# Attention with relative bias, gated feed-forward layers and a recurrent layer

A Trainium2 kernel in Tile, and a series of changes to it. Each change is traced through the code, then its result is given.

Weights arrive in three rotating `raw` buffers; `pump` cuts them into units, and `split` turns each into a hi copy on ScalarE and a lo remainder on VectorE, so that TensorE multiplies in three passes. In `attention`, `local` heads run as generators put in `sides` and advanced by `tick`, while `chain` forms the strided heads' queries and keys with seven block products in place of eight; `token_sums` prepares the token-side sums `T`. Work postponed with `later` runs a counted number of slots afterwards. The tags `g`, `raw`, `ps` and `x_sb` each share a fixed number of slots, and the framework orders every access by tracked dependencies.

## The inputs

The reference program's inputs, by name, type and shape:

~~~text
x: float32 [1, 512, 1024]
norm_mix_pre: float32 [2, 1024]
norm_mix_post: float32 [2, 1024]
norm_ffn_pre: float32 [2, 1024]
norm_ffn_post: float32 [2, 1024]
rel_bias: float32 [32, 24]
attn_w_qkv: float32 [1, 1024, 9216]
attn_w_o: float32 [1, 1024, 1024]
lru_w_in: float32 [1, 1024, 2048]
lru_conv_w: float32 [1, 4, 1024]
lru_conv_b: float32 [1, 1024]
lru_ga_w: float32 [1, 4, 256, 256]
lru_ga_b: float32 [1, 4, 256]
lru_gx_w: float32 [1, 4, 256, 256]
lru_gx_b: float32 [1, 4, 256]
lru_lambda: float32 [1, 1024]
lru_w_out: float32 [1, 1024, 1024]
ffn_w_up: float32 [2, 1024, 6144]
ffn_conv_w: float32 [2, 3, 6144]
ffn_conv_b: float32 [2, 6144]
ffn_w_down: float32 [2, 3072, 1024]
~~~

## The kernel

This version passes the check below. Parts that the changes do not touch are left out, as marked.

~~~python
import math
from contextlib import ExitStack
import numpy as np
import concourse.bass as bass
import concourse.tile as tile
from concourse import mybir
from concourse.masks import make_identity
from concourse._compat import with_exitstack
F32 = mybir.dt.float32
F32R = mybir.dt.float32r
I32 = mybir.dt.int32
AF = mybir.ActivationFunctionType
ALU = mybir.AluOpType
AX = mybir.AxisListType
P = 128
S = 512
D = 1024
KD = D // P
HEADS = 8
HD = 128
D_FF = 3 * D
EPS = 1e-6
NEG = -1e30
BUCKETS = 32
MAX_DISTANCE = 2048
SCALE = HD**-0.5
TOE = 384
HALVES = 16
RAW_BUFS = 3
GEN_BUFS = 29
TOE_BUFS = 2
CP_PAD = 8
WARM = 5
SEVEN = range(3, 11)
AT = {5: 0, 1: 3, 3: 4, 2: 8, 6: 9, 7: 14, 4: 20}
CYCLE = 15
QUAD = {1: 0, 5: 2, 2: 3, 6: 4, 3: 6, 7: 8, 4: 12}
APART, ROUND = 7, 44
QUARTERS = (28, 30, 31, 32, 34, 35, 36, 37, 38, 39, 40, 41, 42, 43, 45, 49)
HALF = ("s1", "w11", "w12", "a22", "s2", "s3", "s4")
SHORT_ORDER = [
    ([0, 1], [0, 1, 2]), ([0], [3]), ([2, 3], [0]), ([1], [3]), ([2, 3], [1]), ([2], [2, 3]), ([3], [2, 3]),
]
def _bucket(dist):
    max_exact = BUCKETS // 2
    d = np.maximum(dist, 1).astype(np.float64)
    large = max_exact + (
        np.log(d / max_exact) / np.log(MAX_DISTANCE / max_exact) * (BUCKETS - max_exact)
    ).astype(np.int32)
    large = np.minimum(large, BUCKETS - 1)
    return np.where(dist < max_exact, dist, large).astype(np.int32)
def _runs(g):
# ... lines 53 to 55 left out
    while i < n:
# ... lines 57 to 59 left out
        if k == i + 1:
            while k < n and b[k] == b[k - 1] + 1 and (k + 1 == n or b[k + 1] != b[k]):
                k += 1
            runs.append((at + i * step, step, k - i, int(b[i]), True))
        else:
            runs.append((at + i * step, step, k - i, int(b[i]), False))
        i = k
    return runs
# ... lines 68 to 93 left out
):
    nc = tc.nc
    ctx.enter_context(tc.manual_schedule())
    cp = ctx.enter_context(tc.tile_pool(name="cp", bufs=1))
    twice = cp.tile([P, CP_PAD], F32, tag="pad", name="pad")
    htp = ctx.enter_context(tc.tile_pool(name="htp", bufs=1))
    wp = ctx.enter_context(tc.tile_pool(name="wp", bufs=HALVES))
    gp = ctx.enter_context(tc.tile_pool(name="gp", bufs=GEN_BUFS))
    sp = ctx.enter_context(tc.tile_pool(name="sp", bufs=8))
    pp = ctx.enter_context(tc.tile_pool(name="pp", bufs=8, space=bass.MemoryType.PSUM))
    dp = ctx.enter_context(tc.tile_pool(name="dp", bufs=1, space=bass.MemoryType.DRAM))
    uid = [0]
    def nm(s):
        uid[0] += 1
        return f"{s}{uid[0]}"
    def gen(dt=F32, s="g"):
        return gp.tile([P, 512], dt, tag="g", name=nm(s))
    def psum(s="ps"):
        return pp.tile([P, 512], F32, tag="ps", name=nm(s))
    def small(cols, s="s"):
        return sp.tile([P, cols], F32, tag=f"s{cols}", name=nm(s))
    mm = nc.tensor.matmul
    ident = cp.tile([P, P], F32, tag="ident", name="ident")
    make_identity(nc, ident)
    X = [cp.tile([P, 4, D], F32, tag="x_sb", name="x_sb")]
    def gain(src, layer, eng=nc.gpsimd):
        g = cp.tile([P, D], F32, tag="gain", name=nm("gain"), bufs=2)
        row = src[layer]
        eng.dma_start(g, bass.AP(tensor=row.tensor, offset=row.offset, ap=[[0, P], [1, D]]))
        return g
    def split(hi, lo, raw):
        nc.scalar.activation(hi, raw, AF.Copy)
        nc.vector.tensor_tensor(lo, raw, hi.bitcast(F32), op=ALU.subtract)
    plan = []
    state = {"dma": 0, "cv": 0, "used": 0, "live": 0, "next": 0, "hold": False, "even": False}
    raws, units, pieces = {}, {}, []
    sides, first_w, first_y, one = [], [], [], []
    def parts_of(kind, raw):
        if kind == "feat":
            return [raw[:, :, m * P : (m + 1) * P] for m in range(2)]
        if kind == "value":
            return [raw[:, 2 * i : 2 * i + 2, :] for i in range(2)]
        if kind == "rows":
            return [raw[:, i : i + 1, :] for i in range(2)]
        return [raw]
    def plain(i, j, raw, last):
        kind = plan[i][0]
        if kind == "rows":
            cuts = [raw[:, :, n : n + 512] for n in (0, 512)]
        else:
            h = raw.shape[1] // 2
            cuts = [raw[:, :h], raw[:, h:]]
        return (i, j), lambda: cuts, last
    def blocks(i):
        raw = raws[i]
        return {
            n: raw[:, 4 * k : 4 * k + 4, m * P : m * P + P]
            for n, m, k in (("w11", 0, 0), ("w12", 0, 1), ("s1", 1, 0), ("a22", 1, 1))
        }
    def add_rows(to, src):
        nc.gpsimd.dma_start(to, src, accum_op=ALU.add)
    def ahead(i):
        assert i < state["dma"]
        add_rows(blocks(i)["s1"], plan[i][3][0][0][:, 4:8, P:256])
    def stream(i0, n):
        items = []
        for c in range(n):
            i = i0 + 2 * c
            def across(i=i):
                x = blocks(i)
                nc.vector.tensor_tensor(x["s1"], x["s1"], x["w11"], op=ALU.add)
            def upper(i=i):
                x = blocks(i)
                nc.vector.tensor_tensor(x["w12"], x["w12"], x["s1"], op=ALU.add)
                add_rows(x["w11"], plan[i][3][0][0][:, 0:4, P:256])
            def value(m, i=i + 1):
                raw = lambda: parts_of("feat", raws[i])[m]
                return (i, m), lambda: [raw()[:, :4], raw()[:, 4:]], m == 1
            for at, item in (
                (-6, (None, lambda i=i: ahead(i))), (0, ("s1", "s1")), (0.1, (None, across)), (1, ("w12", "w12")),
                (2, ("w11", "w11")), (2.1, (None, upper)), (3, value(0)), (5, ("a22", "a22")), (7, ("s4", "w12")),
                (8, ("s2", "s1")), (11, ("s3", "w11")), (12, value(1)),
            ):
                if c or at >= 0:
                    if isinstance(item[0], str):
                        item = ((i, item[0]), lambda i=i, h=item[1]: [blocks(i)[h]], item[0] == "s3")
                    items.append((CYCLE * c + at, item))
        return [item for _, item in sorted(items, key=lambda x: x[0])]
    def strided_stream(i0):
        items = []
        for r in range(4):
            for c in range(4):
                i, o = i0 + 6 * r + c, ROUND * r + APART * c
                def first(i=i):
                    x = blocks(i)
                    nc.vector.tensor_tensor(x["s1"], x["s1"], x["a22"], op=ALU.add)
                def second(i=i):
                    x = blocks(i)
                    nc.vector.tensor_tensor(x["s1"], x["s1"], x["w11"], op=ALU.add)
                    add_rows(x["w11"], plan[i][3][0][0][:, 0:4, P:256])
                def fourth(i=i):
                    x = blocks(i)
                    nc.vector.tensor_tensor(x["w12"], x["w12"], x["s1"], op=ALU.add)
                for at, item in (
                    (0, ("w11", "w11")), (0.1, (None, first)), (2, ("s1", "s1")), (2.1, (None, second)),
                    (3, ("w12", "w12")), (4, ("s2", "s1")), (4.1, (None, fourth)), (6, ("s4", "w12")),
                    (10.5, ("s3", "w11")), (12, ("a22", "a22")),
                ):
                    if isinstance(item[0], str):
                        item = ((i, item[0]), lambda i=i, h=item[1]: [blocks(i)[h]], item[0] == "a22")
                    items.append((o + at, item))
            for u in range(4):
                i = i0 + 6 * r + 4 + u // 2
                def cuts(i=i, m=u % 2):
                    raw = parts_of("value", raws[i])[m]
                    return [raw[:, :1], raw[:, 1:]]
                items.append((ROUND * r + QUARTERS[u], ((i, u % 2), cuts, u % 2 == 1)))
        return [item for _, item in sorted(items, key=lambda x: x[0])]
    def refill():
        i = state["cv"]
        if i >= state["dma"]:
            return
        if plan[i][0] == "quad":
            pieces.extend(strided_stream(i))
            state["cv"] += 24
            return
        if plan[i][0] == "seven":
            n = 1
            while plan[i + 2 * n][0] == "seven":
                n += 1
            pieces.extend(stream(i, n))
            state["cv"] += 2 * n
        else:
            if plan[i + 1 : i + 2] and plan[i + 1][0] == "seven":
                pieces.append((None, lambda: ahead(i + 1)))
            parts = parts_of(plan[i][0], raws[i])
            pieces.extend(plain(i, j, r, j == len(parts) - 1) for j, r in enumerate(parts))
            state["cv"] += 1
    def pump(limit=2):
        for _ in range(limit):
            if not pieces:
                refill()
            while pieces and pieces[0][0] is None:
                pieces.pop(0)[1]()
            if not pieces or pieces[0][0][0] >= state["dma"]:
                continue
            if state["live"] + 2 - (pieces[0][0][1] in HALF) <= HALVES:
                key, cuts, last = pieces.pop(0)
                cuts = cuts()
                his, los = [], []
                for n, raw in enumerate(cuts):
                    hi, lo = (
                        wp.tile([P] + list(raw.shape[1:]), F32R, tag=t, name=nm("w" + t)) for t in ("hi", "lo")
# ... lines 247 to 250 left out
                units[key] = (his, los)
                state["live"] += len(cuts)
                state["used"] += last
                while pieces and pieces[0][0] is None:
                    pieces.pop(0)[1]()
            while state["dma"] < len(plan) and state["dma"] - state["used"] < RAW_BUFS:
                load()
    def load():
        i = state["dma"]
        kind, kd, cols, srcs = plan[i][:4]
        raw = wp.tile([P, kd, cols], F32, tag="raw", name=nm("raw"), bufs=RAW_BUFS)
        at = 0
        for src, n in srcs:
            nc.sync.dma_start(raw[:, :, at : at + n] if kind == "value" else raw[:, at : at + n, :], src)
            at += n
        raws[i] = raw
        state["dma"] += 1
    def chunk():
        i = state["next"]
        state["next"] += 1
        return i
    def take(i, j):
        while (i, j) not in units:
            before = state["live"]
            pump(1)
            assert before != state["live"], (i, j, state)
        return units[i, j]
    def done(n=2):
        state["live"] -= n
    def side(steps, delay=1):
        sides.append([delay, steps])
    due = []
    def later(n, f):
        due.append([n, f])
    def slot(emit, length=1):
        emit()
        for d in list(due):
            d[0] -= 1
            if d[0] < 0:
                due.remove(d)
                d[1]()
        tick(length)
    def fine():
        return 0.25 if state["even"] else 0
    def tick(length=1):
# ... lines 296 to 304 left out
    def drain():
        while sides:
            tick()
    def w_cols(w, c0, normed=False, kind="feat"):
        if normed:
            srcs = [(w[i * 512 : (i + 1) * 512, c0 : c0 + 256].rearrange("(p k) c -> p k c", k=4), 4) for i in range(2)]
        else:
            srcs = [(w[:, c0 : c0 + 256].rearrange("(k p) c -> p k c", p=P), KD)]
        plan.append((kind, KD, 256, srcs))
    def w_value(w, *cuts):
        for i in range(2):
            rows = w[i * 512 : (i + 1) * 512, :]
            plan.append(("value", 4, 512, [(rows[:, c0 : c0 + n].rearrange("(p k) c -> p k c", k=4), n) for c0, n in cuts]))
    def w_rows(w, r0):
        plan.append(("rows", 2, D, [(w[r0 : r0 + 256, :].rearrange("(k p) c -> p k c", p=P), 2)]))
    PASSES = [(0, 0), (0, 1), (1, 0)]
    def mm3(dst, l, r, start, stop):
        for n, (a, b) in enumerate(PASSES):
            mm(dst, l[a], r[b], start=start and n == 0, stop=stop and n == 2)
# ... lines 324 to 338 left out
    def root_table():
        one = small(1)
        nc.scalar.activation(one, ident[:, 0:1], AF.Sqrt)
    def halves(ap):
        return [ap[:, 0:512], ap[:, 512:1024]]
    def new_hT():
        return tuple(htp.tile([P, KD, S], F32R, tag=f"hT{i}", name=nm(f"hT{i}")) for i in range(2))
    def turned(*parts):
        n = sum(src.shape[1] for src in parts) // P
        T = gen(s="T")[:, : n * P]
        at = 0
        for src in parts:
            m = src.shape[1] // P
            nc.vector.transpose(
                T.rearrange("p (c n j) -> p c n j", c=4, j=32)[:, :, at : at + m],
                src.rearrange("p (n c j) -> p c n j", c=4, j=32),
            )
            at += m
        d = dp.tile([P, n * P], F32, name=nm("turned"))
        nc.gpsimd.dma_start(d, T)
        return d
    def fetched(d, n=4):
        t = gen(s="ft")[:, : n * P]
        for c in range(4):
            nc.gpsimd.dma_start(
                t[32 * c : 32 * c + 32].rearrange("j (b x) -> j b x", b=4),
                d.rearrange("(b j) (c x) -> c j b x", j=32, c=4)[c],
            )
        return t.rearrange("p (b n i) -> p n b i", b=4, i=32)
    def prenorm(t, hT, g, wait):
        xh, gh = halves(X[0][:, t, :]), halves(g)
        xs = [gen(s="xs") for _ in range(2)]
        def gained(i):
            nc.vector.tensor_tensor(xs[i], xh[i], gh[i], op=ALU.mult)
# ... lines 373 to 375 left out
        if t:
            yield wait
            transposed(t, xs, hT)
            return
# ... lines 380 to 416 left out
    def first_turned(t, i):
        T = gen(s="T")
        nc.vector.transpose(
            T.rearrange("p (k b c) -> p b k c", k=4, b=4), x_blocks[t, i].rearrange("p (b j k) -> p b k j", b=4, k=4)
        )
        return T
    def first_squares(i):
        for t in range(4):
            junk = gen(s="junk")
            nc.scalar.activation(
                junk, X[0][:, t, i * 512 : i * 512 + 512], AF.Square, accum_out=first_ss[i][:, t : t + 1]
            )
    def first_roots():
        v, q = small(4), small(4)
        y = cp.tile([P, 8], F32, tag="first_y", name="first_y")[:, 0:4]
# ... lines 432 to 438 left out
        row = dp.tile([4, P], F32, name="yrow")
# ... lines 440 to 442 left out
    def root_rows():
        nc.vector.tensor_copy(
            roots[:, 512:D].rearrange("p (r u) -> p r u", r=4), roots[:, 0:512].rearrange("p (u r) -> p r u", r=4)
        )
# ... lines 447 to 450 left out
        def gained(i):
            nc.vector.tensor_tensor(u[i], parts[i], g[:, at[i]], op=ALU.mult)
# ... lines 453 to 458 left out
    def norms(t, banks, post_g, pre_g, hT):
        state["hold"] = t >= 2
        postnorm(t, banks, post_g, hT is None)
        if hT is not None:
            yield from prenorm(t, hT, pre_g, 3 if t == 3 else 4)
        if t == 3:
            state["hold"] = False
# ... lines 466 to 474 left out
    def feat_tiles(n, hT, sink, halves=False):
        if halves:
            ids = [chunk() for _ in range(n)]
            W = {}
# ... lines 479 to 493 left out
    def feat_tile(i, m, hT, sink):
        ps = psum()
        feat(take(i, m), hT, ps, 0, S)
        done()
        rest = sink(ps)
        tick()
        if rest:
            rest()
    def rows_proj(nchunks, act, order, post, pre, eng=nc.gpsimd):
        A = {}
        seq = []
        for _, cs in order:
            seq += [k for c in cs for k in (2 * c, 2 * c + 1) if k not in seq]
        def prep(n):
            for k in seq[:n]:
                if k not in A:
                    A[k] = act(k)
        def run():
            return rows_run(nchunks, A, prep, seq, order, post, pre, eng)
        return prep, run
# ... lines 514 to 558 left out
    def act_split(srcs):
        def f(k):
            hi, lo = gen(F32R, "ahi"), gen(F32R, "alo")
            split(hi, lo, srcs[k])
            return hi, lo
        return f
    def column_rows(parts):
        st = gen(s="st")
        at = 0
        for src, c in parts:
            nc.sync.dma_start(st[at : at + c, :P], src)
            at += c
        return st, at
    def columns(st, n):
        ps = psum("cols")
        nc.tensor.transpose(ps[:, :n], st[:n, :P], ident[:n, :n])
        res = cp.tile([P, n], F32, tag=f"cols{n}", name=nm("cols"), bufs=4 if n == 96 else 1)
        nc.vector.tensor_copy(res, ps[:, :n])
        return res
    ffn_cols, lru_cols = {}, []
    def feature_columns():
# ... lines 580 to 596 left out
        c8 = cp.tile([P, 8], F32, tag="c8", name="c8")
# ... lines 598 to 616 left out
    def ffn(layer, hT, post, pre):
# ... lines 618 to 629 left out
        def begin(b, ps, j):
            m = b % 2
            u = conv(ps, 24 * (b // 2) + 2 * j + m)
            if b < 2:
                gv.append(u)
                return lambda: nc.scalar.activation(u, u, AF.Gelu_apprx_tanh)
            g = gv[2 * j + m]
            return lambda: nc.vector.tensor_tensor(g, g, u, op=ALU.mult)
        def sink(b, ps, j):
            begin(b, ps, j)()
        def tiles(j, i, bs):
            for b in bs:
                feat_tile(i, b % 2, hT, lambda ps: begin(b, ps, j))
# ... lines 643 to 645 left out
        T = []
        for j in range(SEVEN[0]):
            if j == 1:
                side(token_sums(hT, T))
            if j == 0:
                feat_tiles(2, hT, lambda b, ps: sink(b, ps, j), True)
                continue
            tiles(j, chunk(), (0, 1))
            i = chunk()
            tiles(j, i, (2, 3) if j < SEVEN[0] - 1 else (2,))
        i = seven(hT, T, begin, i)
        x_back()
        prep(3)
        for j in range(SEVEN[-1] + 1, 12):
# ... lines 660 to 663 left out
    def x_back():
        X[0] = cp.tile([P, 4, D], F32, tag="x_sb", name=nm("x_sb"))
        nc.gpsimd.dma_start(X[0], kept.pop())
    def token_sums(hT, T, first=False):
        if first:
            x_src = x[0].rearrange("(t p) d -> p t d", p=P)
        else:
            assert len(sides) == 1
            x_src = dp.tile([P, 4, D], F32, name=nm("x_kept"))
            nc.gpsimd.dma_start(x_src, X[0])
        kept.append(x_src)
        homes = cp.tile([P, 4, D], F32R, tag="x_sb", name=nm("T"))
        homes = [homes[:, n] for n in range(4)]
        homes += [cp.tile([P, D], F32R, tag="gain", name=nm("T"), bufs=2) for _ in range(1 if first else 2)]
        homes = [[h[:, 0:512], h[:, 512:1024]] for h in homes]
        if first:
            homes += [[gen(F32R, "T") for _ in range(2)]]
            homes += [[wp.tile([P, 512], F32R, tag=t, name=nm("T")) for _ in range(2)] for t in ("hi", "lo")]
            state["live"] += 2
        else:
            homes += [[gen(F32R, "T") for _ in range(2)] for _ in range(2)]
        homes = [[h.rearrange("p (k t) -> p k t", k=2) for h in hs] for hs in homes]
        yield 1
        def both(k0, n):
            o = gen(s="B").rearrange("p (k t) -> p k t", k=2)
            hi, lo = (h[:, k0 : k0 + 2, n * 256 : n * 256 + 256] for h in hT)
            tt(o, hi.bitcast(F32), lo.bitcast(F32), op=ALU.add)
            return o
        tt = nc.vector.tensor_tensor
        def negative(o, a, b):
            nc.vector.scalar_tensor_tensor(o, a, -1.0, b, op0=ALU.mult, op1=ALU.subtract)
        def whole(k0, n):
            return [both(k0 + 2 * k, n) for k in range(2)]
        def parted(n, b):
            for k in range(2):
                split(homes[2 * n][k], homes[2 * n + 1][k], b[k])
        b11, b12 = whole(0, 0), whole(0, 1)
        yield 1
        for k in range(2):
            tt(b11[k], b11[k], b12[k], op=ALU.subtract)
        parted(0, b11)
        yield 1
        b22 = whole(4, 1)
        for k in range(2):
            if first:
                tt(b12[k], b22[k], b12[k], op=ALU.subtract)
                negative(b22[k], b11[k], b22[k])
            else:
                tt(b12[k], b12[k], b22[k], op=ALU.subtract)
                tt(b22[k], b22[k], b11[k], op=ALU.add)
        yield 1
        parted(1, b22)
        T.extend([homes[2 * n], homes[2 * n + 1]] for n in range(4))
        yield 1 if first else 8
        parted(2, b12)
        yield 1 if first else 3
        b21 = whole(4, 0)
        yield 1
        for k in range(2):
            if first:
                negative(b21[k], b22[k], b21[k])
            else:
                tt(b21[k], b21[k], b22[k], op=ALU.subtract)
        yield 1
        parted(3, b21)
    LEFT = {5: ("s1", 1), 1: ("w11", 0), 3: ("s4", 1), 2: ("w12", 0), 6: ("s2", 1), 7: ("s3", 1), 4: ("a22", 1)}
    def rights(hT, T):
        def block(kr, n):
            return lambda h, k: hT[h][:, 4 * kr + k, n * 256 : n * 256 + 256]
        def turn(n):
            return lambda h, k: T[n][h][k // 2][:, k % 2]
        return {
            1: block(0, 0), 2: block(1, 0), 3: block(1, 1), 5: turn(0), 6: turn(1), 7: turn(2), 4: turn(3),
        }
    def quarters(i, m, hT, finish):
        ps = []
        def quarter(n):
            W = take(i, m)
            if not n:
                ps.append(psum())
            for k in (2 * n, 2 * n + 1):
                mm3(ps[0], [w[k // 4][:, k % 4, :] for w in W], [h[:, k, :] for h in hT], k == 0, k == KD - 1)
            if n % 2:
                done(1)
            if n == 3:
                later(1, lambda: finish(ps[0]))
        return [lambda n=n: quarter(n) for n in range(4)]
    def seven(hT, T, begin, before):
        right = rights(hT, T)
        def finish(b, ps, j):
            f = begin(b, ps, j)
            later(1, f)
        def chain(j, b0):
# ... lines 757 to 759 left out
            def step(n):
                name, b = LEFT[n]
                W = take(i, name)
# ... lines 763 to 766 left out
                p5, z = t[0][:, 0:256], t[0][:, 256:512]
                a = y[0][:, 0:256] if 0 in y else None
                c = y[1][:, 0:256]
                for k in range(4):
                    for q, (wa, ha) in enumerate(PASSES):
                        mm(
                            y[b][:, 0:256], W[wa][0][:, k, :], right[n](ha, k), start=n in (1, 5) and k == q == 0,
                            stop=k == 3 and q == 2, skip_group_check=True,
                        )
                done(1)
                if n == 5:
                    later(1, lambda: nc.scalar.activation(p5, c, AF.Copy))
                elif n == 3:
                    def seed():
                        nc.scalar.activation(z, c, AF.Copy)
                        nc.scalar.activation(c, a, AF.Copy, scale=-1.0)
                    later(1, seed)
                elif n == 6:
# ... lines 785 to 791 left out
        def fillers(i, m, j, b):
            return quarters(i, m, hT, lambda ps: finish(b, ps, j))
# ... lines 794 to 815 left out
    def attention(hT, post, pre):
        rowv = [dp.tile([8, TOE], F32, name=f"rowv{g}") for g in range(3)]
        def biases():
            rb = cp.tile([8, 3, BUCKETS], F32, tag="rb", name="rb")
# ... lines 820 to 831 left out
        def toeplitz(dst, g, h, n):
            o = rowv[g].offset + h * TOE + 257 - n
            nc.gpsimd.dma_start(dst, bass.AP(tensor=rowv[g].tensor, offset=o, ap=[[1, P], [1, n]]))
        tables = {}
        def table(strided, h, take=True):
            if (strided, h) not in tables:
                T = gp.tile([P, 256], F32, tag="toe", name=nm("toe"), bufs=TOE_BUFS)
                for i in range(1 + strided):
                    n = 256 >> strided
                    toeplitz(T[:, i * n : i * n + n], i + strided, h, n)
                tables[strided, h] = T
            return tables.pop((strided, h)) if take else None
        vrows = []
        st0 = cp.tile([P, 4, 2, 8], F32, tag="st0", name="st0")
        o0 = []
        def qk(ps, scale, permute):
            o = gen(s="qk")
            dst = o.rearrange("p (r u) -> p r u", r=4) if permute else o
            src = ps.rearrange("p (u r) -> p r u", r=4) if permute else ps
            row = roots[:, 512:D].rearrange("p (r u) -> p r u", r=4) if permute else roots[:, 0:512]
            if scale is not None:
                nc.vector.scalar_tensor_tensor(dst, src, scale, row, op0=ALU.mult, op1=ALU.mult)
            else:
                nc.vector.tensor_tensor(dst, src, row, op=ALU.mult)
            return o
        def first_values(vs):
            ids = [chunk(), chunk()]
            banks = [psum("v") for _ in range(4)]
            def product(t, u, which=range(6)):
                W = take(ids[u // 2], u % 2)
# ... lines 862 to 887 left out
            T = [first_turned(t, 1) for t in (2, 3)]
# ... lines 889 to 907 left out
            for t in range(4):
                local_value(vs, t, banks[t])
        def local_value(vs, t, bank):
            y = first_y[0][:, t : t + 1]
            if t == 3:
# ... lines 913 to 919 left out
        def products(bank, t, u, W):
            for k in (2 * u, 2 * u + 1):
                for a, b in PASSES:
# ... lines 923 to 928 left out
                    )
        def values(vs):
            ids = [chunk(), chunk()]
            for t in range(4):
                bank = psum("v")
                for u in range(4):
                    products(bank, t, u, take(ids[u // 2], u % 2))
                    if t == 3 and u % 2:
                        done(4)
                local_value(vs, t, bank)
                tick()
        def value_quarters(vs, prep):
            vd = dp.tile([S, 512], F32, name=f"vrows{len(vrows)}")
            vrows.append(vd)
            ids = [chunk(), chunk()]
            banks = {}
            def quarter(t, u):
                if not u:
                    banks[t] = psum("v")
                products(banks[t], t, u, take(ids[u // 2], u % 2))
                if t == 3:
                    done(2)
                if u == 3:
                    later(1, lambda: evict(t))
            def evict(t):
                o = gen(s="v")
                nc.scalar.activation(o, banks[t], AF.Copy, scale=first_y[0][:, t : t + 1])
                nc.sync.dma_start(vd[t * P : (t + 1) * P, :], o)
                if t == 3:
                    by_residue(vd, vs)
                elif t == 1 and prep:
                    prep(2)
            return [lambda t=t, u=u: quarter(t, u) for t in range(4) for u in range(4)]
        def chain(right, out, scale):
            i = chunk()
            y, t = {}, []
            def step(n):
                W = take(i, LEFT[n][0])
# ... lines 967 to 970 left out
                for k in range(4):
                    for q, (wa, ha) in enumerate(PASSES):
                        mm(
                            dst, W[wa][0][:, k, :], right[n](ha, k), start=n in (1, 5) and k == q == 0,
                            stop=k == 3 and q == 2, skip_group_check=True,
                        )
                done(1)
                if n == 1:
                    t.extend(gen(s="part") for _ in range(2))
                if n in (1, 5, 6):
                    to = {1: t[0][:, 0:256], 6: t[0][:, 256:512], 5: t[1][:, 0:256]}[n]
                    later(1, lambda: nc.scalar.activation(to, dst, AF.Copy))
                elif n == 3:
                    def upper():
                        nc.vector.tensor_tensor(t[0], y[0], t[0], op=ALU.add)
                        out[0] = qk(t[0], scale, True)
                    later(1, upper)
                elif n == 7:
                    later(1, lambda: nc.vector.tensor_tensor(y[1][:, 256:512], dst, t[1][:, 0:256], op=ALU.add))
                elif n == 4:
                    def lower():
                        out[1] = qk(y[1], -1.0 if scale is None else -scale, True)
                    later(1, lower)
            return lambda n: lambda: step(n)
        def by_residue(vd, vs):
            for r in range(4):
                o = gen(s="vp")
                nc.sync.dma_start(o, vd.rearrange("(u r) c -> r u c", r=4)[r])
                vs.append(o)
        def qk_sink(q, k):
            def f(b, ps):
                (q if b < 2 else k).append(qk(ps, SCALE if b < 2 else None, False))
            return f
        def vtile(vs, t, part):
            return vs[t][:, part * P : (part + 1) * P]
        def scores(dst, ps, bias, mx):
            nc.vector.tensor_tensor_reduce(
                dst, ps, bias[:, ::-1], scale=1.0, scalar=3 * NEG, op0=ALU.add, op1=ALU.max, accum_out=mx
            )
        def local(h, hh, q, k, v):
            T = table(0, h)
            L = [gen(s="L") for _ in range(2)]
            Sp = [psum("S") for _ in range(2)]
            mx = small(4)
            for a in range(4):
                o = (a % 2) * 256
                lo, k0 = (P, 0) if a == 0 else (0, (a - 1) * P)
                mm(Sp[a // 2][:, o + lo : o + 256], q[hh][:, a * P : (a + 1) * P], k[hh][:, k0 : (a + 1) * P],
                   start=True, stop=True)
            for a in range(4):
                o = (a % 2) * 256
                lo = P if a == 0 else 0
                scores(L[a // 2][:, o + lo : o + 256], Sp[a // 2][:, o + lo : o + 256], T[:, : 256 - lo], mx[:, a : a + 1])
            neg = small(4)
            nc.vector.tensor_scalar(neg, mx, -1.0, None, op0=ALU.mult)
            nc.vector.tensor_copy(st0[:, :, 0, h], mx)
            if fine():
                yield fine()
            for a in range(4):
                o = (a % 2) * 256
                lo = P if a == 0 else 0
                ls = L[a // 2][:, o + lo : o + 256]
                nc.scalar.activation(ls, ls, AF.Exp, bias=neg[:, a : a + 1], accum_out=st0[:, a, 1, h : h + 1])
            if fine():
                yield fine()
            table(*((0, h + 1) if h < 7 else (1, 0)), False)
            ds = [turned(L[0][:, P:], L[1][:, :P]), turned(L[1][:, P:])]
            pts = [fetched(ds[0]), fetched(ds[1], 3)]
            yield 3
            parts = []
            for pt, n in zip(pts, (4, 2)):
                hi, lo = (gen(F32R, t)[:, : n * P] for t in ("phi", "plo"))
                dst = [d.rearrange("p (n b j) -> p n b j", b=4, j=32) for d in (hi, lo)]
                nc.scalar.activation(dst[0], pt[:, :n], AF.Copy)
                nc.vector.tensor_tensor(dst[1], pt[:, :n], dst[0].bitcast(F32), op=ALU.subtract)
                parts.append((hi, lo))
            yield 1
            po, po2 = psum("O"), psum("O")
            for t in range(3):
                w = [vtile([vs], 0, h % 4) for vs in v[t]]
                ps = [p[:, 0 if t != 1 else 256 :][:, :256] for p in parts[t == 2]]
                mm3((po2 if t == 1 else po)[:, t * P : t * P + 256], w, ps, True, True)
            mm(po2[:, 3 * P :], vtile(v, 3, h % 4), pts[1][:, 2], start=True, stop=True)
            o = gen(s="o0")
            nc.scalar.activation(o, po, AF.Copy)
            nc.vector.tensor_tensor(o[:, P:], po2[:, P:], o[:, P:], op=ALU.add)
            o0.append(o)
        def strided(h, hh, qks, v):
# ... lines 1059 to 1061 left out
            T = table(1, h)
            for gi, (q, k) in enumerate(qks):
                ps = psum("S")
                for r in range(4):
                    c = slice(r * P, (r + 1) * P)
                    mm(ps[:, c], q[hh][:, c], k[hh][:, c], start=True, stop=True)
                L = gen(s="L")
                for r in range(4):
                    c = slice(r * P, (r + 1) * P)
                    scores(L[:, c], ps[:, c], T[:, gi * P : gi * P + P], mx[:, 4 * gi + r : 4 * gi + r + 1])
                Ls.append(L)
                yield 0.25
            M, nM, c0, den, s12 = small(4), small(4), small(4), small(4), small(8)
            nc.vector.tensor_tensor(M, mx[:, 0:4], mx[:, 4:8], op=ALU.max)
            nc.vector.tensor_tensor(M, M, st1[:, 0, h, :], op=ALU.max)
            nc.vector.tensor_scalar(nM, M, -1.0, None, op0=ALU.mult)
            nc.vector.tensor_tensor(c0, st1[:, 0, h, :], M, op=ALU.subtract)
            nc.scalar.activation(c0, c0, AF.Exp)
            for gi, L in enumerate(Ls):
                for r in range(4):
# ... lines 1082 to 1085 left out
                    )
            yield 0.25
            nc.vector.tensor_tensor(den, c0, st1[:, 1, h, :], op=ALU.mult)
            nc.vector.tensor_tensor(den, den, s12[:, 0:4], op=ALU.add)
            nc.vector.tensor_tensor(den, den, s12[:, 4:8], op=ALU.add)
            rden = small(4)
            nc.vector.reciprocal(rden, den)
# ... lines 1093 to 1096 left out
            if h < 7:
                table(1, h + 1, False)
                ds = [turned(L) for L in Ls]
            row = dp.tile([P, 4], F32, name=f"crow{h}")
# ... lines 1101 to 1105 left out
            if h < 7:
                yield 5 if h == 6 else 6
            else:
                yield 1.25
                pts = []
                for L in Ls:
                    ps = psum("PT")
                    for r in range(4):
                        c = slice(r * P, (r + 1) * P)
                        nc.tensor.transpose(ps[:, c], L[:, c], ident)
                    pt = gen(s="PT")
                    nc.scalar.activation(pt, ps, AF.Copy)
                    pts.append(pt.rearrange("p (r c) -> p r c", r=4))
                yield 3
            po = psum("O")
            for r in range(4):
                c = slice(r * P, (r + 1) * P)
                for gi in range(2):
                    mm(po[:, c], vtile(v, r, 2 * gi + hh), pts[gi][:, r], start=gi == 0, stop=gi == 1)
            r_u = "p (u r) -> p r u"
            o = o0[h]
            nc.vector.tensor_tensor(o, o, cn, op=ALU.mult)
            if fine():
                yield fine()
            nc.vector.tensor_tensor(
                o.rearrange(r_u, r=4), po.rearrange("p (r u) -> p r u", r=4), o.rearrange(r_u, r=4), op=ALU.add
            )
            oT[h] = o
        st1_box, oT = [], {}
        def regroup():
            rows = dp.tile([S, 16], F32, name="strows")
            nc.gpsimd.dma_start(rows.rearrange("(a p) f -> p a f", p=P), st0.rearrange("p a s h -> p a (s h)"))
            st1 = cp.tile([P, 4, 2, 8], F32, tag="st1", name="st1")
            nc.gpsimd.dma_start(st1.rearrange("p r s h -> p (r s h)"), rows.rearrange("(u r) f -> u (r f)", r=4))
            st1_box.append(st1.rearrange("p r s h -> p s h r"))
            yield 1
        T = []
        build = biases()
        next(build)
        for hp in range(4):
            q, k = [], []
            if hp % 2 == 0:
                v = []
                values(v) if hp else first_values(v)
            if hp == 0:
                side(build)
                side(token_sums(hT, T, True), 2)
            sink = qk_sink(q, k)
            if hp < 3:
                feat_tiles(2, hT, sink)
                for hh in range(2):
                    side(local(2 * hp + hh, hh, q, k, v), 1 + hh)
        feat_tiles(1, hT, sink)
        i = chunk()
        feat_tile(i, 0, hT, lambda ps: sink(2, ps))
        def last_local(ps, v=v):
            sink(3, ps)
            for hh in range(2):
                side(local(6 + hh, hh, q, k, v), 0.5 + hh)
        fill = quarters(i, 1, hT, last_local)
        root_rows()
        prep, run = rows_proj(4, act_split(oT), SHORT_ORDER, post, pre, nc.sync)
        steps = {}
        right = rights(hT, T)
        for hp in range(4):
            pairs, vs = [[[None] * 2 for _ in range(2)] for _ in range(2)], []
            for c in range(4):
                f = chain(right, pairs[c // 2][c % 2], None if c % 2 else SCALE)
                steps.update((ROUND * hp + APART * c + QUAD[p], f(p)) for p in QUAD)
            def heads(hp=hp, pairs=pairs, vs=vs):
                for hh in range(2):
                    side(strided(2 * hp + hh, hh, pairs, vs), 0.25 + hh)
                if hp == 3:
                    x_back()
            end = ROUND * hp + max(QUAD.values()) + 3 * APART
            steps[end] = lambda f=steps[end], g=heads: (f(), later(2, g))
            steps.update((ROUND * hp + n, q) for n, q in zip(QUARTERS, value_quarters(vs, prep if hp == 3 else None)))
        state["even"] = True
        for f in fill[:2]:
            slot(f, 0.25)
        steps[1], steps[5] = fill[2:]
        side(regroup(), 4)
        for n in range(max(steps) + 1):
            if n in steps:
                slot(steps[n], 0.25)
        while due:
            slot(lambda: None, 0.25)
        state["even"] = False
        done()
        prep(4)
        return run()
    def lru(hT, post, pre):
        cl, c8 = lru_cols
        xb, xs = [], []
        def conv(ps, j):
            u = gen(s="xb")
            nc.scalar.activation(u, ps, AF.Identity, scale=cl[:, 24 + j : 25 + j], bias=cl[:, 32 + j : 33 + j])
            for d in (1, 2, 3):
                wc = cl[:, (3 - d) * 8 + j : (3 - d) * 8 + j + 1]
                nc.vector.scalar_tensor_tensor(
                    u[:, d:], ps[:, : S - d], wc, u[:, d:], op0=ALU.mult, op1=ALU.add
                )
            hi, lo = gen(F32R, "xhi"), gen(F32R, "xlo")
# ... lines 1209 to 1212 left out
        def gates(n):
            W = take(chunk(), 0)
# ... lines 1215 to 1232 left out
        def decay(ns):
            js = [2 * n + m for n in ns for m in range(2)]
            at = {}
            for j in js:
                r = rs[j // 2][j % 2]
                a, th = gen(s="a"), gen(s="th")
                nc.scalar.activation(a, r, AF.Exp, scale=c8[:, j : j + 1])
                nc.scalar.activation(th, r, AF.Tanh, scale=cl[:, 56 + j : 57 + j])
                nc.scalar.activation(r, r, AF.Exp, scale=twice[:, j : j + 1])
                at[j] = (a, th, r)
# ... lines 1243 to 1255 left out
        def gate(j):
            if j < len(hs) and j < len(gb):
                nc.vector.tensor_tensor(hs[j], hs[j], gb[j], op=ALU.mult)
        def gate_out(j2):
            def f(m, ps):
                u = gen(s="gb")
                nc.scalar.activation(u, ps, AF.Gelu_apprx_tanh)
                gb.append(u)
                gate(len(gb) - 1)
            feat_tiles(1, hT, f)
# ... lines 1266 to 1307 left out
    def warm(n):
        for _ in range(n):
            mm(warm_ps, one[0][:, :P], one[0], start=True, stop=True)
    first_hT = hT = new_hT()
    first_ss = [small(4) for _ in range(2)]
    roots = cp.tile([P, D], F32, tag="gain", name="roots", bufs=2)
    def x_half(t, i):
        c = slice(i * 512, (i + 1) * 512)
        nc.sync.dma_start(X[0][:, t, c], x[0, t * P : (t + 1) * P, c])
    def w_part(i, k0, k1):
        nc.sync.dma_start(raws[i][:, k0:k1, :], plan[i][3][0][0][:, k0:k1, :])
    first_w.append(cp.tile([P, KD], F32, tag="first_w", name="first_w"))
# ... lines 1320 to 1323 left out
    def x_part(t, i):
        x_blocks[t, i] = o = gen(s="xb")
        src = x[0, t * P : (t + 1) * P, i * 512 : (i + 1) * 512].rearrange("(b j) f -> j b f", j=32)
        for a in range(4):
            nc.sync.dma_start(o[32 * a : 32 * a + 32].rearrange("j (b f) -> j b f", b=4), src[:, :, a * P : (a + 1) * P])
    for i in range(2):
        raws[i] = wp.tile([P, 4, 512], F32, tag="raw", name=nm("raw"), bufs=RAW_BUFS)
# ... lines 1331 to 1356 left out
_INS = [
# ... lines 1358 to 1361 left out
def kernel(**inputs):
# ... lines 1363 to 1369 left out
    for name, value in [(n, inputs[n]) for n in _INS]:
        a = _np.ascontiguousarray(value)
        arrays[f"in_{name}_dram"] = a
        args.append(nc.dram_tensor(f"in_{name}_dram", a.shape, _mybir.dt.from_np(a.dtype), kind="ExternalInput").ap())
    args.append(nc.dram_tensor("out_0_dram", (1, S, D), _mybir.dt.float32, kind="ExternalOutput").ap())
# ... lines 1375 to 1379 left out
~~~

## The check

Each version is built for the chip and then run in the instruction-level simulator with its race detector on. The run must end, and the outputs must be finite and agree with the reference within bounds. A version can fail by a data race (a PSUM bank conflict among them), a semaphore race, a deadlock, NaN or inf, wrong values, a read of memory that it has not written, or a refusal by the build. The simulator fills memory that was never written with NaN and refuses most reads of bytes that still belong to an earlier tile. Tile gives a tile its slot at its first write; tiles of one tag take their slots in the order in which the code first writes them, while other ready work may be reordered; a deadlock over slots is found when the kernel is built.

## Change 1, to the kernel above

~~~diff
--- before.py
+++ after.py
@@ -190,14 +190,16 @@
                 def second(i=i):
                     x = blocks(i)
                     nc.vector.tensor_tensor(x["s1"], x["s1"], x["w11"], op=ALU.add)
-                    add_rows(x["w11"], plan[i][3][0][0][:, 0:4, P:256])
+                def third(i=i):
+                    x = blocks(i)
+                    nc.vector.tensor_tensor(x["w11"], x["s1"], x["a22"], op=ALU.subtract)
                 def fourth(i=i):
                     x = blocks(i)
                     nc.vector.tensor_tensor(x["w12"], x["w12"], x["s1"], op=ALU.add)
                 for at, item in (
                     (0, ("w11", "w11")), (0.1, (None, first)), (2, ("s1", "s1")), (2.1, (None, second)),
-                    (3, ("w12", "w12")), (4, ("s2", "s1")), (4.1, (None, fourth)), (6, ("s4", "w12")),
-                    (10.5, ("s3", "w11")), (12, ("a22", "a22")),
+                    (3, ("w12", "w12")), (4, ("s2", "s1")), (4.1, (None, third)), (4.2, (None, fourth)),
+                    (7.2, ("s3", "w11")), (7.3, ("s4", "w12")), (9.2, ("a22", "a22")),
                 ):
                     if isinstance(item[0], str):
                         item = ((i, item[0]), lambda i=i, h=item[1]: [blocks(i)[h]], item[0] == "a22")
@@ -207,7 +209,7 @@
                 def cuts(i=i, m=u % 2):
                     raw = parts_of("value", raws[i])[m]
                     return [raw[:, :1], raw[:, 1:]]
-                items.append((ROUND * r + QUARTERS[u], ((i, u % 2), cuts, u % 2 == 1)))
+                items.append((ROUND * r + QUARTERS[u if r == 3 else 4 * u], ((i, u % 2), cuts, u % 2 == 1)))
         return [item for _, item in sorted(items, key=lambda x: x[0])]
     def refill():
         i = state["cv"]
~~~

In `strided_stream`, the change forms the `s3` operand by a vector subtraction in `third` instead of `add_rows`, and reorders the later units and value pieces. Two things are to be checked: whether `w11` equals the required sum when `s3` is cut, given the state of `s1` and `a22`, and whether every `take` finds its unit in the new order within `HALVES` live halves.

`first` leaves `s1` = a21 + a22, and `second` at 2.1 adds a11. The unit `s2` is cut at 4; `third` at 4.1 then writes `w11` = (a21 + a22 + a11) − a22 = a11 + a21, the sum that `add_rows` formed. `a22` is unmodified until its own cut at 9.2, the original `w11` was cut at 0, and `fourth` at 4.2 reads `s1` without changing it. The framework orders these accesses of one `raw` tile, `s3` is cut at 7.2, and `a22` remains the last cut.

A chain takes `s4` at 6 and `s3` at 8. Taking `s4` first pops `s3` and the next chain's `w11`, or in a round's last chain a value piece: at most four halves in all. Value pieces stand at 28, 34, 38 and 42 in rounds 0 to 2, yet are first taken at 28, 30, 31 and 32. At slot 32 the live halves are six from three value pieces, one `a22` and two for `T`, nine; 9 + 2 is within 16, so the fourth is popped. Its chunk, the sixth, needs three earlier chunks used, and the first three `a22` cuts, at 9.2, 16.2 and 23.2, precede it.

Verdict: it passes the check.

Result: the version passed the check.

## Change 2, to the kernel above

~~~diff
--- before.py
+++ after.py
@@ -982,8 +982,8 @@
                     later(1, lambda: nc.scalar.activation(to, dst, AF.Copy))
                 elif n == 3:
                     def upper():
-                        nc.vector.tensor_tensor(t[0], y[0], t[0], op=ALU.add)
-                        out[0] = qk(t[0], scale, True)
+                        nc.vector.tensor_tensor(y[0], y[0], t[0], op=ALU.add)
+                        out[0] = qk(y[0], scale, True)
                     later(1, upper)
                 elif n == 7:
                     later(1, lambda: nc.vector.tensor_tensor(y[1][:, 256:512], dst, t[1][:, 0:256], op=ALU.add))
@@ -1008,6 +1008,8 @@
                 dst, ps, bias[:, ::-1], scale=1.0, scalar=3 * NEG, op0=ALU.add, op1=ALU.max, accum_out=mx
             )
         def local(h, hh, q, k, v):
+            if fine():
+                state["hold"] = True
             T = table(0, h)
             L = [gen(s="L") for _ in range(2)]
             Sp = [psum("S") for _ in range(2)]
@@ -1036,6 +1038,8 @@
             table(*((0, h + 1) if h < 7 else (1, 0)), False)
             ds = [turned(L[0][:, P:], L[1][:, :P]), turned(L[1][:, P:])]
             pts = [fetched(ds[0]), fetched(ds[1], 3)]
+            if fine():
+                state["hold"] = h == 6
             yield 3
             parts = []
             for pt, n in zip(pts, (4, 2)):
~~~

The change makes `upper` add into `y[0]` instead of `t[0]` and pass `y[0]` to `qk`, and makes `local` set `state["hold"]` while `fine()` is nonzero. Two things are to be checked: whether `y[0]` is complete, and its bank untouched by other writers, from the addition until `qk` has read it, and whether `hold` is released in time for every later `take` to be served.

`upper` is registered at `n == 3` with `later(1, upper)`, and its addition takes all 512 columns of `y[0]` as finished sums. A [P, 512] F32 tile fills one 2 KiB bank, so `y[0]` shares its bank with no other tile. What the chain still computes ends in `y[1]`: `n == 7` forms `y[1][:, 256:512]`, and `lower` passes `y[1]` to `qk`. Nothing printed but the products fills `y[1][:, 0:256]`, which `lower` also reads, so those of `n == 7` and `n == 4` must accumulate there, outside `y[0]`. Each of the two VectorE instructions has one PSUM tensor input, `y[0]`, beside an SBUF one, and the write is 4-byte, as the Trainium skill's page "PSUM — Partial Sum Buffer" requires. The framework orders `qk` after the addition, and `t[0]` is released one instruction sooner.

Head 6 sets `hold` and leaves it set; head 7, one unit later with the same yields, executes `state["hold"] = h == 6` with `h` equal to 7, which clears it. Sides advance under `hold`: `norms` sets it, yields, and clears it afterwards. Meanwhile `take` itself calls `pump(1)` until its unit exists, popping pieces in the unchanged order under the same `HALVES` test.

Verdict: it passes the check.

Result: the version passed the check.

## Change 3, to the kernel above

~~~diff
--- before.py
+++ after.py
@@ -1116,7 +1116,9 @@
                     pt = gen(s="PT")
                     nc.scalar.activation(pt, ps, AF.Copy)
                     pts.append(pt.rearrange("p (r c) -> p r c", r=4))
-                yield 3
+                if hh:
+                    state["hold"] = False
+                yield 4.25 if hh else 4.5
             po = psum("O")
             for r in range(4):
                 c = slice(r * P, (r + 1) * P)
@@ -1161,7 +1163,7 @@
         def last_local(ps, v=v):
             sink(3, ps)
             for hh in range(2):
-                side(local(6 + hh, hh, q, k, v), 0.5 + hh)
+                side(local(6 + hh, hh, q, k, v), 0.5 + 0.5 * hh)
         fill = quarters(i, 1, hT, last_local)
         root_rows()
         prep, run = rows_proj(4, act_split(oT), SHORT_ORDER, post, pre, nc.sync)
@@ -1174,9 +1176,9 @@
                 steps.update((ROUND * hp + APART * c + QUAD[p], f(p)) for p in QUAD)
             def heads(hp=hp, pairs=pairs, vs=vs):
                 for hh in range(2):
-                    side(strided(2 * hp + hh, hh, pairs, vs), 0.25 + hh)
-                if hp == 3:
-                    x_back()
+                    side(strided(2 * hp + hh, hh, pairs, vs), 0.25 + 0.25 * hh)
+                state["hold"] = True
+                state["quiet"] = hp == 3
             end = ROUND * hp + max(QUAD.values()) + 3 * APART
             steps[end] = lambda f=steps[end], g=heads: (f(), later(2, g))
             steps.update((ROUND * hp + n, q) for n, q in zip(QUARTERS, value_quarters(vs, prep if hp == 3 else None)))
~~~

The change alters delays of the last `local` and the `strided` sides, sets `hold` and `quiet` in `heads`, clears `hold` in the last head, and removes the `x_back()` call from `heads`. Two things are to be checked: whether `X[0]` names a tile holding the residual rows when `postnorm` next reads it, and whether every `take` is served while `hold` stays set.

`token_sums` draws `homes` with tag `x_sb`, which has one slot in `cp`. Its first write is `parted(0, b11)`, through `split`: `nc.scalar.activation(hi, raw, AF.Copy)`. That slot belongs to the original `X[0]` until the last access of that tile. `x_back()` in `heads` gave `X[0]` a new tile; without it `X[0]` still names the old one, and `norms` after the output projection calls `prenorm`, which reads `X[0][:, t, :]`.

That projection needs `oT`, which `strided` fills from the outputs of `chain`; its `n == 5` product reads `turn(0)`, `T[0]`, whose tiles lie in `homes`. So `homes` waits for the old tile, and the old tile's release waits for readers of `homes`, with one slot between them. ScalarE, which issues in the written order under `tc.manual_schedule()`, stops at the copy. Later splits queue behind it, so the three `raw` slots stay held. VectorE stops at the `lo` that reads `hi`, the four `S` banks of heads 0 and 1 and the four feature banks of `hp` 1 are not emptied, all eight `ps` slots fill, and `values` cannot write its first bank.

`hold` does not enter: `take` calls `pump(1)` itself, and the stall precedes `heads`.

Verdict: it deadlocks.

Result: the version deadlocked.

~~~text
DeadlockException: Deadlock detected!
Tile raw127_682 (needed by I-683, InstDMACopy from kernel.py::264) is waiting for a slot of tag 'raw' of pool 'wp' (bufs=3); all of that tag's slots are held by raw109_582, raw70_440, raw89_510.
Tile T93_558 (needed by I-670, InstActivation from kernel.py::125) is waiting for a slot of tag 'x_sb' of pool 'cp' (bufs=1); all of that tag's slots are held by x_sb_83.
Tile v192_958 (needed by I-959, InstMatmult from kernel.py::923) is waiting for a slot of tag 'ps' of pool 'pp' (bufs=8); all of that tag's slots are held by S135_724, S136_725, S154_804, S155_805, ps128_685, ps150_771, ps170_854, ps177_902.
If the tiles on a line above must be live at the same time, raise bufs= for their tag or give some of them another tag.
  line 1377, in kernel: with _tile.TileContext(nc) as tc:
~~~
